# A change to a kernel

A Trainium2 kernel in raw Bass. Each change is traced through the code before it is run; then its result is given, and at the end why.

## The inputs

From the reference program:

~~~python
D_MODEL = 1024
BATCH = 1
SEQ = 512
DEPTH = 1
A_HEADS = 8
A_KV_HEADS = 2
A_HEAD_DIM = 64
IDX_HEADS = 8
IDX_DIM = 64
TOPK_MAX = 256
B_HEADS = 8
B_HEAD_DIM = 64
A_WIDTH = A_HEADS * A_HEAD_DIM
B_WIDTH = B_HEADS * B_HEAD_DIM
MIX_WIDTH = A_WIDTH + B_WIDTH
A_KV_WIDTH = A_KV_HEADS * A_HEAD_DIM
IDX_Q_WIDTH = IDX_HEADS * IDX_DIM
IN_SPLITS = (A_WIDTH, A_KV_WIDTH, A_KV_WIDTH, IDX_Q_WIDTH, IDX_DIM, IDX_HEADS,
             B_WIDTH, B_WIDTH, B_WIDTH, B_HEADS)
IN_COLS = sum(IN_SPLITS)
Q_BLOCK = 128
N_GROUPS = 4
EXPERTS_PER_GROUP = 8
N_EXPERTS = N_GROUPS * EXPERTS_PER_GROUP
TOPK_EXPERT = 2
D_FF_EXPERT = D_MODEL // 4
N_MOD = 6
EPS = 1e-6
GRID_W = 64
CTX_LEN = 256
N_ADA = 6
DIFF_HEADS = 8
DIFF_DH = 64
Q_W = 2 * DIFF_HEADS * DIFF_DH
K_W = 2 * DIFF_HEADS * DIFF_DH
V_W = DIFF_HEADS * 2 * DIFF_DH
ATTN_OUT = V_W
Q_BLK = 128
ROPE_BASE = 10000.0
SGU_CHUNK = 128
SGU_GROUPS = 8
SGU_W = 1024
SGU_GROUP_W = SGU_W // SGU_GROUPS
Z_W = 2 * SGU_W
PEER_HEADS = 8
def setup_inputs(seed=0):
    out = dict(first_inputs(seed))
    for name, value in second_inputs(seed + 1).items():
        if name != "x":
            out[name + "_2"] = value
    return out
def setup_inputs(seed=0):
    import zlib
    import numpy as np
    out = dict(_drawn_inputs(seed))
    spreads = {}
    factors = {'g_out_a': 6.637,
     'g_out_b': 6.79,
     'g_ffn': 6.056,
     'b_group': 8.0,
     'b_router': 6.998,
     'g_final': 3.298,
     'g_pre_mix_2': 6.171,
     'g_post_mix_2': 8.0,
     'g_pre_ffn_2': 2.774,
     'g_post_ffn_2': 64.0,
     'b_gate_2': 8.0,
     'lambda_q1_2': 4.559,
     'lambda_k1_2': 3.015,
     'lambda_q2_2': 8.0,
     'lambda_k2_2': 8.0,
     'subln_g_2': 50.168,
     'sgu_ln_g_2': 21.702,
     'sgu_ln_b_2': 21.769,
     'sgu_b_2': 21.757}
    for name, (base, spread) in spreads.items():
        noise = np.random.default_rng([zlib.crc32(name.encode()), seed]).standard_normal(out[name].shape)
        drawn = base * np.exp(spread * noise) if base else spread * noise
        out[name] = __import__('jax').numpy.asarray(drawn.astype(out[name].dtype))
    for name, factor in factors.items():
        out[name] = (out[name] * factor).astype(out[name].dtype)
    return out
~~~

## The kernel

This version passes the check below. Parts that the changes do not touch are left out, as marked.

~~~python
import math
from contextlib import ExitStack
import numpy as np
import concourse.bass as bass
import concourse.mybir as mybir
F32 = mybir.dt.float32
F32R = mybir.dt.float32r
U32 = mybir.dt.uint32
BF16 = mybir.dt.bfloat16
ACT = mybir.ActivationFunctionType
ALU = mybir.AluOpType
AX = mybir.AxisListType
P = 128
SEQ, D = 512, 1024
CTX = 256
KC = D // P
TT = SEQ // P
BANK = 512
SLOTS, TILE = 4, 2048
EPS, LN_EPS = 1e-6, 1e-5
HEADS, DH = 8, 64
TOPK = min(256, SEQ // 4)
GROUPS, PER_GROUP = 4, 8
EXPERTS, FF = GROUPS * PER_GROUP, D // 4
HALF = P // 2
EXTRA = 2 * SEQ // HALF
STEPS = (EXPERTS + EXTRA) // 2
DOUBLES = EXPERTS - STEPS
NO_PICK = 2 * SEQ
DIFF_HEADS = 8
KEYS = CTX + SEQ
KT = KEYS // P
LAMBDA_INIT = 0.2
SGU_GROUPS = 8
PEER_HEADS, PEER_KEYS, PEER_TOPK = 8, 128, 16
LOW_ROWS = 32
PAIRS = PEER_HEADS * PEER_TOPK
BATCHES = PEER_KEYS // 2
SPAN = 64
DENSE = SEQ - P
CHOICE_LOOPS = (0, 3, 6, 8, 10)
ROW_SLOTS, MORE_SLOTS = 3, 7
EARLY_DOTS, GATE_DOTS = 50, 104
CHANGE_DOTS = GATE_DOTS + 4
QUARTERS = 4
MASKED, FILL, TAKEN = -1e30, -1e38, -3e38
TAKEN_BELOW = -2e38
AQ, IQ, BQ, BK, AK, IK = 0, 4, 8, 12, 16, 17
FM_CHUNKS = 18
SMALL = 144
G_MIX, G_OUT, G_FFN, G_FINAL, G_PRE_MIX, G_POST_MIX, G_PRE_FFN, G_POST_FFN = range(0, 64, 8)
B_GATE, SUBLN, LAMBDA, N_VECS = 64, 80, 81, 85
N_MOD = 6 * KC
ADA_C, ADA_B1, ADA_B2, N_ADA = 0, 24, 24 + N_MOD, 24 + 2 * N_MOD
SHIFT_1, SCALE_1, GATE_1, SHIFT_2, SCALE_2, GATE_2 = range(0, N_MOD, KC)
STAGES = [("ada1", 8), ("in1", 11), ("out1", 4), ("z2", 8), ("gate2", 8), ("branch_sgu2", 4),
          ("qk2", 8), ("v2", 4), ("branch_attn2", 4), ("out2", 4), ("query", 8), ("peer", PEER_KEYS)]
FIRST = {}
N_TILES = 0
for _name, _n in STAGES:
    FIRST[_name] = N_TILES
    N_TILES += _n
COUNT = dict(STAGES)
MOD_SLOTS = 3
RSTD_BANK = 6
CUM_BANK = 0
SPANS = D // BANK
# ... lines 68 to 73 stand in the diff
    def __init__(self, sem, left):
        self.sem, self.left = sem, left
    def at(self, n):
        return self.sem, self.left + n
class Steps:
    def __init__(self, eng, sem):
        self.eng, self.sem, self.n = eng, sem, 0
    def __call__(self, ins):
        ins.then_inc(self.sem, 1)
        self.n += 1
        self.eng.wait_ge(self.sem, self.n)
def wait_tile(k, pe, n):
    pe.wait_ge(k.tile_loaded[n % SLOTS], 16 * (n // SLOTS + 1))
def slot(k, n):
    return k.ring[:, n % SLOTS, :]
def stream(k, sp, first, count):
    for n in range(first, first + count):
        sp.wait_ge(k.w_ready, split_number(n) + 1)
        sp.dma_start(slot(k, n + SLOTS), k.weights[n + SLOTS]).then_inc(k.tile_loaded[n % SLOTS], 16)
def split_number(n):
    return n - FIRST["in1"]
def parts(k, n):
    return k.w_hi[:, split_number(n) % 2], k.w_lo[:, split_number(n) % 2]
def wait_split(k, pe, n):
    pe.wait_ge(k.w_ready, split_number(n) + 1)
# ... lines 99 to 108 stand in the diff
    high_part(k, act, first + i + 1)
def low_parts(k, pool, first, count):
    for i in range(count):
        low_part(k, pool, first + i + 1)
def split_products(k, out, hi, lo, x_hi, x_lo, start, stop):
    k.nc.tensor.matmul(out, hi, x_hi, start=start, stop=False)
    k.nc.tensor.matmul(out, hi, x_lo, start=False, stop=False)
    return k.nc.tensor.matmul(out, lo, x_hi, start=False, stop=stop)
def split_stage(k, source):
    nc = k.nc
    high = k.activation_high
    turn, k.activations = k.activations, k.activations + 1
    with nc.Block(no_gpsimd_drain=True) as block:
        @block.scalar
        def _(act):
            for c in range(KC):
                nc.scalar.activation(k.h_hi[:, c], source[:, c], ACT.Copy).then_inc(high, 1)
        @block.vector
        def _(dve):
            for c in range(KC):
                dve.wait_ge(high, KC * turn + c + 1)
                nc.vector.tensor_tensor(k.h_lo[:, c], source[:, c], k.h_hi[:, c].bitcast(F32), ALU.subtract)
def stage_loads(k, count):
    earlier, k.stage_load_count = k.stage_load_count, k.stage_load_count + 16 * count
    return k.stage_loaded, earlier
def start_stage(k):
    nc = k.nc
    tile_used, cond_ready, rows_copied, turned, diagonal_ready = (
        k.sem(f"ada_{s}") for s in ("tile_used", "cond_ready", "rows_copied", "turned", "diagonal_ready"))
    squared, summed, totalled, rooted, _ = k.norm_sems
    n1 = COUNT["ada1"]
    assert n1 == 2 * SLOTS
    per_span = BANK // P
    order = (0, 2, 1, 3, 4, 6, 5, 7)
    by_tensor, by_vector = (0, 1, 4, 5), (2, 3, 6, 7)
    rows = k.ada_rows
    square, sums, acc = k.proj[:, 0:KC], k.proj[:, KC], k.proj[:, KC + 1:KC + 3]
    diagonal = k.proj[:, KC + 3].rearrange("p (t n) -> p t n", t=TT)
    root, rstd = k.proj[:, KC + 4, 0:TT], k.proj[:, KC + 5, 0:TT]
    mod_bank, sum_bank = 2, 3
    products = 4
    with nc.Block(no_gpsimd_drain=True) as block:
        @block.sync
        def _(sp):
            for n in order[:SLOTS]:
                sp.dma_start(slot(k, n), k.weights[n]).then_inc(k.tile_loaded[n], 16)
            for i, n in enumerate(order):
                if n in by_tensor:
                    sp.wait_ge(tile_used, by_tensor.index(n) + 1)
                else:
                    sp.wait_ge(k.mod_summed, products * (by_vector.index(n) + 1))
                sp.dma_start(slot(k, n), k.weights[n + SLOTS]).then_inc(k.tile_loaded[n % SLOTS], 16)
                if i == SLOTS - 1:
                    for m in range(MOD_SLOTS):
                        load_mod_tile(k, sp, m)
        @block.scalar
        def _(act):
            act.dma_start(k.ada_vecs[:], k.d["ada_vecs"]).then_inc(k.moved, 16)
            act.dma_start(k.ident[:], k.d["ident"]).then_inc(k.moved, 16)
            k.moves = 2
            act.dma_start(k.vecs[:], k.d["vecs"]).then_inc(k.loaded, 16)
            act.dma_start(k.x[:], k.d["x"]).then_inc(k.loaded, 16)
# ... lines 171 to 184 left out
        def _(pool):
            low_part(k, pool, FIRST["in1"])
        @block.tensor
        def _(pe):
            def row_part(i):
                n = by_tensor[i]
                wait_tile(k, pe, n)
                for j in range(KC // 2):
                    kc = (n % 2) * (KC // 2) + j
                    mm = nc.tensor.matmul(k.psum[0:1, i // 2], k.cond[:, kc, 0:1], slot(k, n)[:, j * BANK:(j + 1) * BANK],
                                          start=kc == 0, stop=kc == KC - 1)
                mm.then_inc(tile_used, 1)
            def turn_row(b):
                span = by_tensor[2 * b] // 2
                pe.wait_ge(rows_copied, b + 1)
                for c in range(per_span):
                    at = span * per_span + c
                    mm = nc.tensor.matmul(k.psum[:, mod_bank, at:at + 1], rows[0:1, b, c * P:(c + 1) * P], k.ident[0:1, 0:1],
                                          start=True, stop=True)
                mm.then_inc(turned, 1)
            def turn_sum(b):
                span = by_vector[2 * b] // 2
                pe.wait_ge(k.mod_summed, 2 * products * (b + 1))
                for c in range(per_span):
                    at = span * per_span + c
                    mm = nc.tensor.matmul(k.psum[:, mod_bank, at:at + 1], acc[:, b, c * P:(c + 1) * P], k.ones[:, 0:1], start=True, stop=True)
# ... lines 211 to 229 left out
        def _(dve):
            step = k.vstep
            def sum_part(i):
                n, b = by_vector[i], i // 2
                dve.wait_ge(k.tile_loaded[n % SLOTS], 16 * (n // SLOTS + 1))
                for j in range(KC // 2):
                    kc, weights = (n % 2) * (KC // 2) + j, slot(k, n)[:, j * BANK:(j + 1) * BANK]
# ... lines 237 to 264 left out
            step(nc.vector.tensor_tensor(k.mod1[:, 0:4 * per_span], k.psum[:, mod_bank, 0:4 * per_span],
# ... lines 266 to 292 left out
def mod_turn(k, pe, spans, first_unit, u, bank):
    buffers = k.mod_acc.shape[1]
    span = [i for i, vectors in enumerate(spans) for _ in vectors][u]
    pe.wait_ge(k.mod_used, 2 * (span + 1) + (0 if first_unit == 0 else EARLY_MOD_TILES))
    for m in range(BANK // P):
        at = u * (BANK // P) + m
        mm = k.nc.tensor.matmul(k.psum[:, bank, at:at + 1], k.mod_acc[:, u % buffers, m * P:(m + 1) * P], k.ones[:, 0:1],
                                start=True, stop=True)
    mm.then_inc(k.mod_turned, 1)
def chunk_products(k, pe, out, tiles, c, source, done):
    n = tiles + c // 2
    hi, lo = parts(k, n)
    wait_split(k, pe, n)
    for kc in range(KC):
        at = ((c % 2) * KC + kc) * P
        mm = split_products(k, out, hi[:, at:at + P], lo[:, at:at + P], source[0][:, kc], source[1][:, kc], kc == 0, kc == KC - 1)
    mm.then_inc(done, 1)
def row_products(k, pe, outs, tiles, tokens, done, free=None, between=None):
    for i in range(2):
        wait_split(k, pe, tiles + i)
        hi, lo = parts(k, tiles + i)
        for t, out in enumerate(outs):
            if i == 0 and free is not None:
                free(t)
            for j in range(KC // 2):
                kc, columns = i * (KC // 2) + j, slice(j * BANK, (j + 1) * BANK)
                x_hi, x_lo = tokens(t, kc)
                mm = split_products(k, out, x_hi, x_lo, hi[:, columns], lo[:, columns], kc == 0, kc == KC - 1)
            mm.then_inc(done, 1)
        if i == 0 and between is not None:
            between()
def token_parts(k, t, kc):
    return k.h_hi[:, kc, t * P:(t + 1) * P], k.h_lo[:, kc, t * P:(t + 1) * P]
def in_projection_stage(k):
    nc = k.nc
    done, copied, rows_done = (k.sem(f"in1_{s}") for s in ("done", "copied", "rows_done"))
    at_vector, at_scalar = k.forget_sems
    consts_loaded, earlier_consts = k.loaded, 32
    loaded, earlier_loads = stage_loads(k, 1)
    first = FIRST["in1"]
    n_fm = FM_CHUNKS // 2
    scaled = k.norm_sems[4]
    norm, k.norms = k.norms, k.norms + 1
    high_turn, k.activations = k.activations, k.activations + 1
    assert norm == 0 and high_turn == 0
    gain, shift = k.mod1[:, SCALE_1:SCALE_1 + KC], k.mod1[:, SHIFT_1:SHIFT_1 + KC]
    units, mod_bank = sum(len(vectors) for vectors in EARLY_SPANS), 4 + TT - 1
    with ExitStack() as scope:
        w_small = scope.enter_context(nc.sbuf_tensor("w_small", [P, KC, SMALL], F32))
        b_row = k.pick_weight[:].rearrange("p a b -> p (a b)")
        spare = k.o[:].rearrange("p t d -> p (t d)")
        tri = spare[:, 0:TILE].rearrange("p (t n) -> p t n", t=TT)
        k.head_raw = spare[:, TILE:TILE + HEADS * P].rearrange("p (h n) -> p h n", h=HEADS)
        k.slope_raw = spare[:, TILE + HEADS * P:TILE + HEADS * P + SEQ]
        log_f = spare[:, TILE + HEADS * P + SEQ:2 * TILE].rearrange("p (t n) -> p t n", t=TT)
        z, (mag, e) = k.small[:, :, 136:144], (k.squares[:, :, i] for i in range(2))
        def used(i):
            return (done, 2 * (i + 1)) if i < n_fm else (rows_done, 1 + TT * (i - n_fm + 1))
        with nc.Block(no_gpsimd_drain=True) as block:
            @block.sync
            def _(sp):
                sp.dma_start(w_small[:], k.d["w_small"]).then_inc(loaded, 16)
                n = MOD_SLOTS
                for i in range(n_fm + 2):
                    stream(k, sp, first + i, 1)
                    while n < min(EARLY_MOD_TILES, MOD_SLOTS + 3 * (i + 1)):
                        load_mod_tile(k, sp, n)
                        n += 1
                    if i == n_fm:
                        assert n == EARLY_MOD_TILES and EARLY_MOD_TILES % MOD_SLOTS == 0
                        sp.dma_start(b_row, k.d["b_forget"][0].partition_broadcast(P)).then_inc(consts_loaded, 16)
                        sp.wait_ge(k.mod_used, EARLY_MOD_TILES - MOD_SLOTS + 1)
                        sp.dma_start(tri, k.d["tri"]).then_inc(consts_loaded, 16)
                        sp.wait_ge(k.mod_used, EARLY_MOD_TILES - MOD_SLOTS + 2)
                        sp.dma_start(k.head_raw, k.d["head_rows"]).then_inc(consts_loaded, 16)
# ... lines 368 to 374 stand in the diff
                hi, lo = parts(k, first)
                for kc in range(KC):
                    pe.wait_ge(k.low_ready, kc + 1)
                    for c in range(2):
                        at = (c * KC + kc) * P
                        mm = split_products(k, k.psum[:, c], hi[:, at:at + P], lo[:, at:at + P], k.h_hi[:, kc], k.h_lo[:, kc],
                                            kc == 0, kc == KC - 1)
                        if kc == KC - 1:
                            mm.then_inc(done, 1)
                for c in range(2, FM_CHUNKS):
# ... lines 385 to 392 stand in the diff
                def sum_log_f():
                    pe.wait_ge(consts_loaded, earlier_consts + 64)
                    pe.wait_ge(copied, FM_CHUNKS)
                    pe.wait_ge(at_vector, 3)
                    for t in range(TT):
                        nc.tensor.matmul(k.psum[:, CUM_BANK], log_f[:, t], tri[:, t], start=t == 0, stop=t == TT - 1)
                pe.wait_ge(loaded, earlier_loads + 16)
                pe.wait_ge(copied, FM_CHUNKS - 2)
                pe.wait_ge(k.shifted, KC)
                for t in range(TT):
                    for kc in range(KC):
# ... lines 404 to 409 stand in the diff
            def _(act):
                for c in range(KC):
                    act.wait_ge(scaled, c + 1)
                    nc.scalar.activation(k.h_hi[:, c], k.h[:, c], ACT.Identity, bias=shift[:, c:c + 1]).then_inc(k.activation_high, 1)
                for c in range(FM_CHUNKS):
                    if c % 2 == 0:
                        next_high(k, act, first, c // 2, used)
                    if 4 <= c < 4 + KC:
                        act.wait_ge(k.low_ready, c - 3)
                        nc.scalar.activation(k.h[:, c - 4], k.h[:, c - 4], ACT.Identity, bias=shift[:, c - 4:c - 3]).then_inc(k.shifted, 1)
                    act.wait_ge(done, c + 1)
                    query = c < IQ or BQ <= c < BK
                    nc.scalar.activation(k.proj[:, c], k.psum[:, c % 4], ACT.Copy, scale=DH ** -0.5 if query else 1.0).then_inc(
                        copied, 1)
                next_high(k, act, first, n_fm, used)
                act.wait_ge(at_vector, 1)
                nc.scalar.activation(e, mag, ACT.Exp, scale=-1.0).then_inc(at_scalar, 1)
                act.wait_ge(at_scalar, 1)
                nc.scalar.activation(e, e, ACT.Ln, bias=1.0).then_inc(at_scalar, 1)
                next_high(k, act, first, n_fm + 1, used)
            @block.vector
            def _(dve):
                def make_low(c):
                    dve.wait_ge(k.activation_high, c + 1)
                    nc.vector.scalar_tensor_tensor(k.h_lo[:, c], k.h[:, c], shift[:, c:c + 1], k.h_hi[:, c].bitcast(F32), ALU.add,
                                                   ALU.subtract).then_inc(k.low_ready, 1)
                for c in range(KC):
                    nc.vector.scalar_tensor_tensor(k.h[:, c], k.x[:, c], gain[:, c:c + 1], k.psum[:, RSTD_BANK], ALU.mult, ALU.mult).then_inc(
                        scaled, 1)
                    if c >= 1:
# ... lines 440 to 446 stand in the diff
                                        k.ada_vecs[:, ADA_B1 + at:ADA_B1 + at + single], ALU.add).then_inc(k.vstep.sem, 1)
                per = BANK // P
                both = k.psum[:, mod_bank, single:single + 4 * KC].rearrange("p (s v m) -> p v s m", v=2, m=per)
                for v in range(2):
                    nc.vector.tensor_tensor(k.mod2[:, v, 0:2 * KC].rearrange("p (s m) -> p s m", m=per), both[:, v],
                                            k.ada_vecs[:, ADA_B2:ADA_B2 + 2 * KC].rearrange("p (s m) -> p s m", m=per),
                                            ALU.add).then_inc(k.vstep.sem, 1)
                k.vstep.n += 3
                dve.wait_ge(k.vstep.sem, k.vstep.n)
                dve.sem_inc(k.mod_read, 1)
                fold(k, k.mod1[:, SCALE_2:SCALE_2 + KC], G_FFN, 1.0)
                fold(k, k.mod2[:, 0, SCALE_1:SCALE_1 + KC], G_PRE_MIX, 1.0)
                fold(k, k.mod2[:, 1, SCALE_1:SCALE_1 + KC], G_PRE_MIX, 1.0)
                k.vstep(nc.vector.memset(log_f, 0.0))
                dve.wait_ge(consts_loaded, earlier_consts + 64)
                dve.wait_ge(rows_done, 1)
                for i in range(2):
                    k.vstep(nc.vector.tensor_copy(k.small[:, 2 * i:2 * i + 2], k.psum[:, 2 + i, 0:2 * SMALL].rearrange(
                        "p (t n) -> p t n", t=2)))
                k.vstep(nc.vector.tensor_tensor(z, z, b_row.unsqueeze(1).broadcast_to([P, TT, HEADS]), ALU.add))
                nc.vector.scalar_tensor_tensor(mag, z, -1.0, z, ALU.mult, ALU.max).then_inc(at_vector, 1)
                dve.wait_ge(at_scalar, 2)
                for row in (0, LOW_ROWS):
                    nc.vector.scalar_tensor_tensor(log_f[:, :, row:row + HEADS], z, 0.0, e, ALU.min, ALU.subtract).then_inc(at_vector, 1)
                for t in range(TT):
                    dve.wait_ge(rows_done, 1 + TT + t + 1)
                    nc.vector.tensor_copy(k.v_b[:, t], k.psum[:, 4 + t])
def head_half(chunk_view, half):
    return chunk_view[half * DH:(half + 1) * DH]
def attention_stage(k):
    nc = k.nc
    square_done, scored, maxed, exped, turned, turned_copied, weighed, out_copied, masks_ready = (
        k.sem(f"attn_{s}") for s in ("square_done", "scored", "maxed", "exped", "turned", "turned_copied", "weighed", "out_copied",
                                     "masks_ready"))
    pair_high, pair_low = k.pair_sems
    index_done, relued, added = (k.sem(f"index_{s}") for s in ("done", "relued", "added"))
    at_vector, at_scalar = k.forget_sems
    loaded, earlier_loads = stage_loads(k, 1)
    index_pairs = HEADS // 2
    per_pair = TT - 1
    index_units = [(q, i) for q in range(index_pairs) for i in range(1, TT)]
    pairs = [(a, g) for a in (1, 0) for g in range(HEADS // 2)]
    units = [(p, i) for p in range(len(pairs)) for i in range(TT)]
    n = len(units)
    first_sparse = n // 2
    choices = TOPK // 8 * 2
    per_unit = choices // first_sparse
    assert choices == per_unit * first_sparse
    DEEP = 3
    def heads(p):
        a, g = pairs[p]
        return (g, g + HEADS // 2) if a == 0 else (2 * g, 2 * g + 1)
    def sources(q):
        if q < index_pairs:
            return (k.proj[:, IQ + q], slice(0, SEQ)), (k.proj[:, IK], slice(SEQ, 2 * SEQ))
        a, g = pairs[q - index_pairs]
        query, key = (AQ + g, AK) if a == 0 else (BQ + g, BK + g)
        return (k.proj[:, query], slice(0, SEQ)), (k.proj[:, key], slice(SEQ, 2 * SEQ))
    with ExitStack() as scope:
        def sb(name, shape, kind=F32):
            return scope.enter_context(nc.sbuf_tensor(name, shape, kind))
        spare, used = k.h[:].rearrange("p c n -> p (c n)"), [0]
# ... lines 509 to 516 left out
        pairs_hi, pairs_lo = (sb(f"attn_pairs_{part}", [P, 2, 2 * SEQ], F32R) for part in ("hi", "lo"))
# ... lines 518 to 520 left out
        with nc.Block(no_gpsimd_drain=True) as block:
# ... lines 522 to 525 left out
            def _(pe):
                def index_score(v):
# ... lines 528 to 535 left out
                    hi, lo = pairs_hi[:, q % 2], pairs_lo[:, q % 2]
                    for step, (stationary, moving) in enumerate(((hi, hi), (hi, lo), (lo, hi))):
# ... lines 538 to 541 left out
                def score(u):
                    p, i = units[u]
# ... lines 544 to 552 left out
                    hi, lo = pairs_hi[:, (index_pairs + p) % 2], pairs_lo[:, (index_pairs + p) % 2]
                    for step, (stationary, moving) in enumerate(((hi, hi), (hi, lo), (lo, hi))):
# ... lines 555 to 572 left out
                def turn(u):
                    i = units[u][1]
# ... lines 575 to 582 left out
                def weigh(u):
                    p, i = units[u]
# ... lines 585 to 604 left out
            def _(dve):
                def maxima(u):
                    w = P * (units[u][1] + 1)
# ... lines 608 to 610 left out
                def normalise(u):
                    p, i = units[u]
# ... lines 613 to 654 left out
                nc.vector.scalar_tensor_tensor(low, k.psum[LOW_ROWS:LOW_ROWS + HEADS, CUM_BANK], -1.0, low.bitcast(F32), ALU.mult,
                                               ALU.subtract).then_inc(at_vector, 1)
# ... lines 657 to 669 left out
                        mark_chosen()
                    if t < n:
                        maxima(t)
                    if t < first_sparse:
                        for c in range(per_unit):
                            choose(per_unit * t + c)
                    if t > DEEP:
                        normalise(t - DEEP - 1)
            @block.gpsimd
            def _(pool):
                for q in range(index_pairs + len(pairs)):
                    for s, (source, at_columns) in enumerate(sources(q)):
                        pool.wait_ge(pair_high, 2 * q + s + 1)
                        nc.gpsimd.tensor_tensor(pairs_lo[:, q % 2, at_columns], source, pairs_hi[:, q % 2, at_columns].bitcast(F32),
                                                ALU.subtract).then_inc(pair_low, 1)
            @block.scalar
            def _(act):
                def split(q):
                    if 2 <= q < index_pairs + 2:
                        act.wait_ge(index_done, per_pair * (q - 1))
                    if q >= index_pairs + 2:
                        act.wait_ge(scored, TT * (q - index_pairs - 1))
                    for source, at_columns in sources(q):
                        nc.scalar.activation(pairs_hi[:, q % 2, at_columns], source, ACT.Copy).then_inc(pair_high, 1)
                def relu(v):
                    w = P * (index_units[v][1] + 1)
                    act.wait_ge(index_done, v + 1)
                    if v >= 2:
                        act.wait_ge(added, 2 * (v - 1))
                    nc.scalar.activation(probs[:, v % 2, :, 0:w], k.psum[:, index_bank(v):index_bank(v) + 2, 0:w], ACT.Relu).then_inc(relued, 1)
                def exp(u):
                    w = P * (units[u][1] + 1)
                    act.wait_ge(maxed, u + 1)
                    if u == 0:
                        act.wait_ge(added, 2 * len(index_units))
                    if u >= DEEP:
                        act.wait_ge(turned, u - DEEP + 1)
                    for j in range(2):
                        v = 2 * u + j
                        nc.scalar.activation(probs[:, u % DEEP, j, 0:w], k.psum[:, 2 * (u % 2) + j, 0:w], ACT.Exp, bias=neg_max[:, v:v + 1],
                                             accum_out=total[:, v:v + 1]).then_inc(exped, 1)
                def copy_turned(u):
                    w = P * (units[u][1] + 1)
                    act.wait_ge(turned, u + 1)
                    if u >= 2:
                        act.wait_ge(weighed, u - 1)
                    nc.scalar.activation(probs_t[:, u % 2, :, 0:w], k.psum[:, 4:6, 0:w], ACT.Copy).then_inc(turned_copied, 1)
                def square(u):
                    p, i = units[u]
                    a = pairs[p][0]
                    act.wait_ge(out_copied, u + 1)
                    if u >= 2:
                        act.wait_ge(square_done, 2 * (u - 1))
                    for j, h in enumerate(heads(p)):
                        at = a * HEADS * DH + h * DH
                        nc.scalar.activation(squared[:, u % 2, j], k.o[:, i, at:at + DH], ACT.Square,
                                             accum_out=k.squares[:, i, a, h:h + 1]).then_inc(square_done, 1)
                split(0)
                nc.scalar.activation(k.neg_cum[:], k.psum[:, CUM_BANK], ACT.Copy, scale=-1.0).then_inc(at_scalar, 1)
                split(1)
                for v, (q, i) in enumerate(index_units):
                    relu(v)
# ... lines 732 to 744 stand in the diff
        Again(sem, n) for sem in (scored, maxed, turned, turned_copied, weighed, out_copied)]
def head_norm_stage(k, name, groups, gain, squares, gain_scale=1.0):
    nc = k.nc
    std_ready, scaled, turned, copied, rooted = k.head_norm_sems
    turn, k.head_norms = k.head_norms, k.head_norms + 1
    high = k.activation_high
    high_turn, k.activations = k.activations, k.activations + 1
    width = D // groups
    with ExitStack() as scope:
        total = scope.enter_context(nc.sbuf_tensor(f"{name}_total", [P, TT, groups], F32))
        rstd = scope.enter_context(nc.sbuf_tensor(f"{name}_rstd", [P, TT, groups], F32))
        gains = scope.enter_context(nc.sbuf_tensor(f"{name}_gains", [P, KC], F32))
        with nc.Block(no_gpsimd_drain=True) as block:
            @block.vector
            def _(dve):
                step = k.vstep
                step(nc.vector.tensor_scalar(gains[:], gain, gain_scale, None, ALU.mult))
                if squares.shape[-1] > 1:
                    step(nc.vector.tensor_reduce(total[:], squares, AX.X, ALU.add))
                else:
                    step(nc.vector.tensor_copy(total[:], squares.rearrange("p t g n -> p t (g n)")))
                nc.vector.tensor_scalar(total[:], total[:], 1.0 / width, EPS, ALU.mult, ALU.add).then_inc(std_ready, 1)
                dve.wait_ge(rooted, turn + 1)
                step(nc.vector.reciprocal(rstd[:], total[:]))
                for t in range(TT):
                    rows = k.o[:, t].rearrange("p (g n) -> p g n", g=groups)
                    nc.vector.tensor_tensor(rows, rows, rstd[:, t].unsqueeze(2).broadcast_to([P, groups, width]),
                                            ALU.mult).then_inc(scaled, 1)
                for c in range(KC):
                    dve.wait_ge(high, KC * high_turn + c + 1)
                    nc.vector.scalar_tensor_tensor(k.h_lo[:, c], k.psum[:, c % 4], gains[:, c:c + 1], k.h_hi[:, c].bitcast(F32), ALU.mult,
                                                   ALU.subtract).then_inc(copied, 1)
            @block.tensor
            def _(pe):
                pe.wait_ge(scaled, TT * turn + TT)
                for c in range(KC):
                    if c >= 4:
                        pe.wait_ge(copied, KC * turn + c - 3)
                    for t in range(TT):
                        mm = nc.tensor.transpose(k.psum[:, c % 4, t * P:(t + 1) * P], k.o[:, t, c * P:(c + 1) * P], k.ident[:])
                    mm.then_inc(turned, 1)
            @block.scalar
            def _(act):
                act.wait_ge(std_ready, turn + 1)
                nc.scalar.activation(total[:], total[:], ACT.Sqrt).then_inc(rooted, 1)
                for c in range(KC):
                    act.wait_ge(turned, KC * turn + c + 1)
                    nc.scalar.activation(k.h_hi[:, c], k.psum[:, c % 4], ACT.Copy, scale=gains[:, c:c + 1]).then_inc(high, 1)
def out_projection_stage(k):
    nc = k.nc
    done, added, squared, summed, biased, scaled = (k.sem(f"out1_{n}") for n in ("done", "added", "squared", "summed", "biased", "scaled"))
    consts, earlier_consts = stage_loads(k, 6)
    first = FIRST["out1"]
    n = GROUPS + EXPERTS
    def used(i):
        return (done, 2 * (i + 1))
    with ExitStack() as scope:
        def sb(name, shape):
            return scope.enter_context(nc.sbuf_tensor(name, shape, F32))
        w_route, w_scaled, b_route = sb("w_route", [P, KC, n]), sb("w_route_scaled", [P, KC, n]), sb("b_route", [P, n])
        spare = k.o[:].rearrange("p t d -> p (t d)")
        shift_rows, square = spare[:, 0:D].rearrange("p (c n) -> p c n", c=KC), spare[:, D:2 * D].rearrange("p (r n) -> p r n", r=2)
        sums, before = spare[:, 2 * D:2 * D + SEQ], spare[:, 3 * D:3 * D + P]
        with nc.Block(no_gpsimd_drain=True) as block:
# ... lines 809 to 820 left out
            def _(pool):
                low_parts(k, pool, first, COUNT["out1"])
# ... lines 823 to 882 left out
def first_of_largest(k, sb, name, values, n, prio):
# ... lines 884 to 888 left out
    step(nc.vector.tensor_tensor(less[:], values, top[:].unsqueeze(2).broadcast_to(shape), ALU.subtract))
# ... lines 890 to 906 left out
def route_stage(k):
# ... lines 908 to 917 left out
    with ExitStack() as scope:
# ... lines 919 to 934 left out
        with nc.Block(no_gpsimd_drain=True) as block:
# ... lines 936 to 943 left out
            def _(dve):
# ... lines 945 to 968 left out
                nc.vector.tensor_tensor(delta[:], top2[:], top1[:], ALU.subtract).then_inc(at_vector, 1)
# ... lines 970 to 986 left out
                step(nc.vector.tensor_tensor(base[:], total, sums[0][:, PAD:], ALU.subtract))
                step(nc.vector.scalar_tensor_tensor(base[:], base[:], float(E - 1), k.iota_row[:, 0:E], ALU.add, ALU.subtract))
# ... lines 989 to 1260 left out
def qk_stage(k):
# ... lines 1262 to 1264 left out
    first = FIRST["qk2"]
    n = 2 * KC
    units, mod_bank, first_unit = len(LATE_SPANS), 6, sum(len(vectors) for vectors in EARLY_SPANS)
    mod_tiles = 2 * units
# ... lines 1269 to 1271 left out
    with ExitStack() as scope:
# ... lines 1273 to 1277 left out
        with nc.Block(no_gpsimd_drain=True) as block:
# ... lines 1279 to 1291 left out
            def _(pool):
                for i in range(KC):
                    low_part(k, pool, first + i + 1)
                    if 1 <= i <= 2:
                        for c in range((i - 1) * KC // 2, i * KC // 2):
                            pool.wait_ge(ctx_high, c + 1)
                            nc.gpsimd.tensor_tensor(k.ctx_lo[:, c], k.h_ctx[:, c], k.ctx_hi[:, c].bitcast(F32), ALU.subtract).then_inc(
                                ctx_low, 1)
            @block.tensor
            def _(pe):
# ... lines 1302 to 1308 left out
                for c in range(n):
# ... lines 1310 to 1321 left out
                    if c >= 2:
                        for u in range(summed(c - 3) // 2, summed(c - 2) // 2):
                            mod_turn(k, pe, LATE_SPANS, first_unit, u, mod_bank)
# ... lines 1325 to 1345 left out
            def _(dve):
# ... lines 1347 to 1357 left out
                dve.wait_ge(k.mod_turned, first_unit + units)
                k.vstep(nc.vector.tensor_tensor(k.mod2[:, 0, GATE_1:N_MOD], k.psum[:, mod_bank, 0:4 * KC],
# ... lines 1360 to 1363 left out
def values_stage(k):
    nc = k.nc
    done, copied = k.sem("v2_done"), k.sem("v2_copied")
    first = FIRST["v2"]
    def used(i):
        return (done, KT * (i + 1))
    with nc.Block(no_gpsimd_drain=True) as block:
# ... lines 1371 to 1374 left out
        def _(pool):
            low_parts(k, pool, first, 4)
# ... lines 1377 to 1396 left out
def combine_projection_stage(k):
# ... lines 1398 to 1402 left out
    first = FIRST["z2"]
# ... lines 1404 to 1412 left out
    with ExitStack() as scope:
# ... lines 1414 to 1420 left out
        with nc.Block(no_gpsimd_drain=True) as block:
# ... lines 1422 to 1430 left out
            def _(pool):
                low_parts(k, pool, first, 8)
            @block.tensor
            def _(pe):
# ... lines 1435 to 1461 left out
                hi, lo = parts(k, first)
                for kc in range(KC):
                    pe.wait_ge(low, kc + 1)
                    for c in range(2):
                        at = (c * KC + kc) * P
                        mm = split_products(k, k.psum[:, z_banks[c]], hi[:, at:at + P], lo[:, at:at + P], k.h_hi[:, kc], k.h_lo[:, kc],
# ... lines 1468 to 1482 left out
            def _(dve):
# ... lines 1484 to 1512 left out
                def make_low(c):
                    dve.wait_ge(high, c + 1)
                    nc.vector.scalar_tensor_tensor(k.h_lo[:, c], z[:, c], shift[:, c:c + 1], k.h_hi[:, c].bitcast(F32), ALU.add,
                                                   ALU.subtract).then_inc(low, 1)
# ... lines 1517 to 1562 left out
def sgu_gates_stage(k, early):
# ... lines 1564 to 1570 left out
    first = FIRST["gate2"]
# ... lines 1572 to 1589 left out
    with nc.Block(no_gpsimd_drain=True) as block:
# ... lines 1591 to 1608 left out
        def _(pool):
            low_parts(k, pool, first, ALL // 2)
# ... lines 1611 to 1673 left out
        def _(dve):
# ... lines 1675 to 1683 left out
            for t in range(TT):
                step(nc.vector.tensor_scalar(vz[:, t], vz[:, t], moments[:, t, 0:1], std[:, t:t + 1], ALU.subtract, ALU.mult))
# ... lines 1686 to 1695 left out
            for g in range(SGU_GROUPS):
                dve.wait_ge(*u_high.at(g + 1))
                nc.vector.tensor_tensor(u_lo[:, g], k.u[:, g], u_hi[:, g].bitcast(F32), ALU.subtract).then_inc(u_low.sem, 1)
# ... lines 1699 to 1720 left out
def diff_attention_stage(k):
# ... lines 1722 to 1727 left out
    units = [(i, h) for h in range(DIFF_HEADS) for i in range(TT)]
# ... lines 1729 to 1732 left out
    n = len(units)
    DEEP = 3
    HALF_KEYS = KEYS // 2
    with ExitStack() as scope:
# ... lines 1737 to 1742 left out
        with nc.Block(no_gpsimd_drain=True) as block:
            @block.tensor
            def _(pe):
                def score(u, j):
                    i, h = units[u]
# ... lines 1748 to 1751 left out
                    hi, lo = (head_half(part[:, h % 2], j) for part in (pairs_hi, pairs_lo))
                    queries = slice(KEYS + i * P, KEYS + (i + 1) * P)
                    split_products(k, k.psum[:, 2 * j, :], hi[:, queries], lo[:, queries], hi[:, 0:BANK], lo[:, 0:BANK], True, True)
                    split_products(k, k.psum[:, 2 * j + 1, 0:KEYS - BANK], hi[:, queries], lo[:, queries], hi[:, BANK:KEYS],
                                   lo[:, BANK:KEYS], True, True).then_inc(scored, 1)
# ... lines 1757 to 1765 left out
                def weigh(u):
                    h = units[u][1]
# ... lines 1768 to 1786 left out
            def _(dve):
# ... lines 1788 to 1801 left out
                def copy_out(u):
                    i, h = units[u]
# ... lines 1804 to 1809 left out
                step(nc.vector.tensor_tensor(neg_lam[:], lam_exp[:, 1:2], lam_exp[:, 0:1], ALU.subtract))
                step(nc.vector.tensor_scalar(neg_lam[:], neg_lam[:], LAMBDA_INIT, None, ALU.subtract))
# ... lines 1812 to 1819 left out
            def _(pool):
                for h in range(DIFF_HEADS):
                    for s, (source, at_columns) in enumerate(sources(h)):
                        pool.wait_ge(pair_high, earlier_parts + 2 * h + s + 1)
                        nc.gpsimd.tensor_tensor(pairs_lo[:, h % 2, at_columns], source, pairs_hi[:, h % 2, at_columns].bitcast(F32),
                                                ALU.subtract).then_inc(pair_low, 1)
            @block.scalar
            def _(act):
# ... lines 1828 to 1841 left out
                def copy_turned(u):
                    for half in range(2):
                        act.wait_ge(turned, 2 * u + half + 1)
                        if u >= 2:
                            act.wait_ge(weighed, u - 1)
                        nc.scalar.activation(probs_t[:, u % 2, half * HALF_KEYS:(half + 1) * HALF_KEYS],
                                             k.psum[:, 4 + half, 0:HALF_KEYS], ACT.Copy).then_inc(turned_copied, 1)
# ... lines 1849 to 1852 left out
                def square(u):
                    i, h = units[u]
# ... lines 1855 to 1859 left out
                for t in range(n + DEEP + 2):
                    if t < n:
                        exp(t)
                        i, h = units[t]
                        if i == 1 and 1 <= h < DIFF_HEADS - 1:
                            split(h + 1)
                    if 2 <= t < n + 2:
                        copy_turned(t - 2)
                    if t > DEEP + 1:
                        square(t - DEEP - 2)
def mix_query_stage(k, mix, tail, choice):
# ... lines 1871 to 1879 left out
    first, first_out, first_query = FIRST["branch_attn2"], FIRST["out2"], FIRST["query"]
# ... lines 1881 to 1910 left out
    with nc.Block(no_gpsimd_drain=True) as block:
# ... lines 1912 to 1920 left out
        def _(pool):
            low_parts(k, pool, first, KC + 8)
        @block.tensor
        def _(pe):
# ... lines 1925 to 1934 left out
            for c in range(KC):
                if c >= 4:
                    pe.wait_ge(*y_copied.at(c - 3))
                hi, lo = parts(k, first_out + c // 2)
                wait_split(k, pe, first_out + c // 2)
                for kc in range(KC):
# ... lines 1941 to 1943 left out
                    mm = split_products(k, k.psum[:, 4 + c % 4], hi[:, at:at + P], lo[:, at:at + P], hi_parts[:, kc], lo_parts[:, kc],
# ... lines 1945 to 1953 left out
            hi, lo = parts(k, first_query)
            wait_split(k, pe, first_query)
            for kc in range(KC):
                pe.wait_ge(*input_low.at(kc + 1))
                for c in range(2):
                    at = (c * KC + kc) * P
                    mm = split_products(k, k.psum[:, 2 + c], hi[:, at:at + P], lo[:, at:at + P], hi_parts[:, kc], lo_parts[:, kc],
# ... lines 1961 to 1982 left out
        def _(dve):
            dve.wait_ge(k.moved, 16 * earlier_moves)
            for c in range(KC):
# ... lines 1986 to 1990 left out
                nc.vector.tensor_tensor(lo_parts[:, c], k.u[:, c], hi_parts[:, c].bitcast(F32), ALU.subtract).then_inc(mixed_low.sem, 1)
# ... lines 1992 to 2011 left out
            def low(c):
                dve.wait_ge(*input_high.at(c + 1))
                nc.vector.scalar_tensor_tensor(lo_parts[:, c], y[:, c], shift[:, c:c + 1], hi_parts[:, c].bitcast(F32), ALU.add,
                                               ALU.subtract).then_inc(input_low.sem, 1)
# ... lines 2016 to 2070 left out
def split_high(k, act, m, r):
    n = FIRST["peer"] + r
    act.wait_ge(k.tile_loaded[n % SLOTS], (m - r) * (16 // SLOTS) + 16 * (n // SLOTS + 1))
    k.nc.scalar.activation(parts(k, n)[0], slot(k, n), ACT.Copy).then_inc(k.w_high, 1)
def split_low(k, eng, m):
    n = FIRST["peer"] + m
    hi, lo = parts(k, n)
    eng.wait_ge(k.w_high, split_number(n) + 1)
    eng.tensor_tensor(lo, slot(k, n), hi.bitcast(F32), ALU.subtract).then_inc(k.w_ready, 1)
# ... lines 2080 to 2116 left out
def wait_parts(k, eng, m):
    eng.wait_ge(k.w_ready, m + (split_number(FIRST["peer"]) + 1))
def refill(k, sp, m, r):
# ... lines 2120 to 2122 left out
    sp.dma_start(slot(k, n), source).then_inc(k.tile_loaded[n % SLOTS], 16)
# ... lines 2124 to 2150 left out
def peer_choice_stage(k):
# ... lines 2152 to 2157 left out
    H, K = PEER_HEADS, PEER_TOPK
    with ExitStack() as scope:
# ... lines 2160 to 2162 left out
        top, index_u, index = sb("sub_top", [P, 2 * H, K]), sb("sub_index_u", [P, 2 * H, K], U32), sb("sub_index", [P, 2 * H, K])
# ... lines 2164 to 2169 left out
        with nc.Block(no_gpsimd_drain=True) as block:
# ... lines 2171 to 2190 left out
            def _(dve):
# ... lines 2192 to 2229 left out
                for t in range(TT):
                    best_of(t, [k.scores[:, t, c] for c in range(2 * H)], lambda j: top[:, j], lambda j: index_u[:, j])
                    step(nc.vector.tensor_copy(index[:], index_u[:]))
# ... lines 2233 to 2244 left out
                    for s, at in ((0, place_a), (1, place_b)):
# ... lines 2246 to 2250 left out
                        lists = index[:].rearrange("p (h s) n -> p h s n", s=2)
# ... lines 2252 to 2257 left out
                    nc.vector.tensor_tensor(expo[:], best[:], best[:, :, 0:1].broadcast_to([P, H, K]), ALU.subtract).then_inc(ready, 1)
# ... lines 2259 to 2318 left out
def peer_tail_stage(k, tail):
# ... lines 2320 to 2383 left out
    def each_step(eng, step, peeled=0):
        for b in range(peeled):
            step(b, b)
        with eng.Fori(peeled // SLOTS, loops) as g:
# ... lines 2388 to 2391 left out
    with nc.Block(no_gpsimd_drain=True) as block:
# ... lines 2393 to 2447 left out
        def _(dve):
# ... lines 2449 to 2462 left out
            def low(b, r):
                dve.wait_ge(a_high, b + 1)
                nc.vector.tensor_tensor(a_lo[:, r % 2].rearrange(flat), hid[:, r % 2], a_hi[:, r % 2].rearrange(flat).bitcast(F32),
                                        ALU.subtract).then_inc(a_ready, 1)
# ... lines 2467 to 2646 left out
def build(nc, d):
    with ExitStack() as whole:
# ... lines 2649 to 2674 left out
        k.w_high, k.w_ready = k.sem("tile_high"), k.sem("tile_split")
# ... lines 2676 to 2685 left out
        with ExitStack() as main:
            (k.x,) = place(main, x=[P, KC, SEQ])
            k.ada_vecs, k.cond = place(main, ada_vecs=[P, N_ADA], cond=[P, KC, 3])
            with ExitStack() as scope:
                k.o, k.squares = place(scope, o=[P, TT, D], squares=[P, TT, 2, HEADS])
                with ExitStack() as attention:
                    k.proj, k.v_b, k.small = place(attention, proj=[P, FM_CHUNKS, SEQ], v_b=[P, TT, HEADS * DH], small=[P, TT, SMALL])
# ... lines 2693 to 2774 left out
def pack_weights(i):
# ... lines 2776 to 2783 left out
    put("in1", FM_CHUNKS // 2, token_major(bv))
# ... lines 2785 to 2875 left out
~~~

## The check

Each version is built for the chip and then run in the instruction-level simulator with its race detector on. The run must end, and the outputs must be finite and agree with the reference within bounds. A version can fail by a data race, a semaphore race, a deadlock, NaN or inf, wrong values, a read of memory that it has not written, or a refusal by the build. The simulator fills memory that was never written with NaN and refuses most reads of bytes that still belong to an earlier tile. The race detector takes semaphore waits and drains, with what follows from them, as order. Queue order serves between TensorE's matmuls and transposes, except in the row-tile case below; on another engine it does not order a compute instruction's write after an earlier compute instruction's read, whatever the distance. It also counts as data races, when nothing orders them, two engines on one PSUM bank and 32-partition quadrant, reads included; two matmuls from different row tiles of one tiling mode into one bank and quadrant; and two Pool instructions in which different Q7 cores both read or both write the same 16 partitions, the cores being counted from each operand's start partition. A wait on an engine's compute instruction covers its earlier compute instructions. Most reads of SBUF or PSUM bytes last written under another tensor's name are refused, padding included.

## Change 1, to the kernel above

~~~diff
--- before.py
+++ after.py
@@ -68,6 +68,8 @@
 EARLY_SPANS = [(0,)] * (4 * SPANS) + [(1, 2)] * (2 * SPANS)
 LATE_SPANS = [(1,)] * (4 * SPANS)
 EARLY_MOD_TILES = 2 * len(EARLY_SPANS)
+SUMMED_FIRST = (0, 4, 7, 11, 14, 17, 19, 21, 22, 24)
+TURN_AFTER = (2, 3, 4, 5, 6, 7, 8, 10, 12, 13, 14, 15, 16, 17)
 class Core:
     pass
 class Again:
@@ -99,10 +101,10 @@
 def high_part(k, act, n):
     wait_tile(k, act, n)
     k.nc.scalar.activation(parts(k, n)[0], slot(k, n), ACT.Copy).then_inc(k.w_high, 1)
-def low_part(k, pool, n):
+def low_part(k, eng, n):
     hi, lo = parts(k, n)
-    pool.wait_ge(k.w_high, split_number(n) + 1)
-    k.nc.gpsimd.tensor_tensor(lo, slot(k, n), hi.bitcast(F32), ALU.subtract).then_inc(k.w_ready, 1)
+    eng.wait_ge(k.w_high, split_number(n) + 1)
+    eng.tensor_tensor(lo, slot(k, n), hi.bitcast(F32), ALU.subtract).then_inc(k.w_ready, 1)
 def next_high(k, act, first, i, used):
     if i > 0:
         act.wait_ge(*used(i - 1))
@@ -368,7 +370,7 @@
                         sp.dma_start(k.slope_raw, k.d["slope_pos"]).then_inc(consts_loaded, 16)
             @block.gpsimd
             def _(pool):
-                low_parts(k, pool, first, n_fm + 2)
+                low_part(k, pool, first + n_fm + 2)
             @block.tensor
             def _(pe):
                 wait_split(k, pe, first)
@@ -385,8 +387,8 @@
                     if c >= 4:
                         pe.wait_ge(copied, c - 3)
                     chunk_products(k, pe, k.psum[:, c % 4], first, c, (k.h_hi, k.h_lo), done)
-                    if c >= FM_CHUNKS - units:
-                        mod_turn(k, pe, EARLY_SPANS, 0, c - (FM_CHUNKS - units), mod_bank)
+                    if c in TURN_AFTER:
+                        mod_turn(k, pe, EARLY_SPANS, 0, TURN_AFTER.index(c), mod_bank)
                 def free(t):
                     if 4 + t == mod_bank:
                         pe.wait_ge(k.mod_read, 1)
@@ -404,6 +406,8 @@
                         mm = nc.tensor.matmul(k.psum[:, 2 + t // 2, (t % 2) * SMALL:(t % 2 + 1) * SMALL],
                                               k.h[:, kc, t * P:(t + 1) * P], w_small[:, kc], start=kc == 0, stop=kc == KC - 1)
                 mm.then_inc(rows_done, 1)
+                for u in range(len(TURN_AFTER), units):
+                    mod_turn(k, pe, EARLY_SPANS, 0, u, mod_bank)
                 row_products(k, pe, [k.psum[:, 4 + t] for t in range(TT)], first + n_fm, lambda t, kc: token_parts(k, t, kc), rows_done, free,
                              sum_log_f)
             @block.scalar
@@ -440,7 +444,10 @@
                         make_low(c - 1)
                 make_low(KC - 1)
                 for i in range(EARLY_MOD_TILES):
+                    if i in SUMMED_FIRST:
+                        low_part(k, nc.vector, first + 1 + SUMMED_FIRST.index(i))
                     mod_sum(k, dve, EARLY_SPANS, 0, 0, i)
+                low_part(k, nc.vector, first + len(SUMMED_FIRST))
                 dve.wait_ge(k.mod_turned, units)
                 at, single = GATE_1, 4 * KC
                 nc.vector.tensor_tensor(k.mod1[:, at:at + single], k.psum[:, mod_bank, 0:single],
@@ -732,13 +739,13 @@
                     if i == 1 and q >= 1:
                         split(q + 1)
                 for t in range(n + DEEP + 2):
+                    if 2 <= t < n + 2:
+                        copy_turned(t - 2)
                     if t < n:
                         exp(t)
                         p, i = units[t]
                         if i == 1 and p < len(pairs) - 1:
                             split(index_pairs + p + 1)
-                    if 2 <= t < n + 2:
-                        copy_turned(t - 2)
                     if t > DEEP + 1:
                         square(t - DEEP - 2)
     k.again = [Again(square_done, 2 * n), Again(exped, 2 * n)] + [
~~~

### Trace

1. The diff, hunk by hunk.
- Constants: `SUMMED_FIRST` (10 entries, last 24) and `TURN_AFTER` (14 entries).
- `low_part`: the subtract is issued on the passed `eng`; semaphores `w_high`, `w_ready`.
- `in_projection_stage`, Pool: only tile `first + n_fm + 2` remains.
- PE chunk loop: `mod_turn` follows chunks in `TURN_AFTER`; bank 7, `mod_used`, `mod_turned`.
- PE, after the `w_small` matmuls: the remaining `mod_turn` units.
- DVE: `low_part` calls placed among the `mod_sum` calls, plus one after the loop.
- `attention_stage`, ACT: `copy_turned(t - 2)` moves ahead of `exp(t)` and `split`.

2. Numbers. `SPANS` = 2, so `EARLY_SPANS` has 8 + 4 = 12 entries and `EARLY_MOD_TILES` = 24. `units` = 8·1 + 4·2 = 16. `n_fm` = 9, `mod_bank` = 7, `first` = 8, so `split_number(first + j)` = j. Unit to span: u = 0..7 gives span u; u = 8,9 span 8; 10,11 span 9; 12,13 span 10; 14,15 span 11.

3. Legality. `eng.tensor_tensor` on the Pool handle or on `nc.vector` with three SBUF operands starting at partition 0 has the same form as the one in `split_low`. Both inputs start in quadrant 0, so the quadrant hang clause does not apply. `eng.wait_ge` on `nc.vector` is a wait on the DVE queue. No space is added.

4. Which tiles get a low part? Before: `low_parts(k, pool, first, n_fm + 2)` covered j = 1..11. Now `for i in range(EARLY_MOD_TILES)` runs i = 0..23. Hits: i = 0→j 1, 4→2, 7→3, 11→4, 14→5, 17→6, 19→7, 21→8, 22→9. The entry 24 is never reached by the loop. After the loop, `first + len(SUMMED_FIRST)` is j = 10. Pool does j = 11. All eleven tiles are covered once, and `w_ready` ends at 12 as before, counting tile 0 from `start_stage`.

5. Does `w_ready` still count in tile order with two producers? Pool waits `w_high >= 12`, raised by `next_high(k, act, first, n_fm + 1, used)` with i = 10. That call first waits `used(9)` = `(rows_done, 1 + TT·1)` = 5. `rows_done` reaches 5 only after `row_products` pass i = 0, behind `wait_split(tiles + 0)` = `w_ready >= 10`. So Pool's increment follows tile 9's low part, and waits for values up to 10 are met only by DVE increments.

6. The wait for 11. It appears twice: `wait_split(k, pe, tiles + 1)` for j = 10, and `stream` for n = first + 10, `sp.wait_ge(k.w_ready, 11)`. The eleventh increment is meant to be DVE's tile 10. Can Pool's tile 11 increment arrive unordered with it? The chain to Pool's increment is: `rows_done >= 5` ← PE pass i = 0, in which `free(3)` (4 + 3 == `mod_bank`) executes `pe.wait_ge(k.mod_read, 1)` before the matmuls whose last increment makes 5. On DVE, `dve.sem_inc(k.mod_read, 1)` comes after `dve.wait_ge(k.vstep.sem, k.vstep.n)`, which waits on three adds issued after `low_part` for j = 10. A wait on an engine's compute instruction covers its earlier compute instructions, so tile 10's subtract and increment are complete. A second link exists on ACT: `act.wait_ge(at_vector, 1)` precedes the i = 10 `next_high` and waits on a later DVE instruction. Value 11 has one possible source.

7. Can DVE's tile 10 deadlock? It waits `w_high >= 11`, from `next_high(..., n_fm, used)`, which waits `used(8)` = `(done, 18)` and stands before `act.wait_ge(at_vector, 1)`. `done` = 18 needs chunk 17, which needs `w_ready >= 9` (tile 8, DVE at i = 21) and the turns before it. Neither `mod_read` nor `rows_done` lies on that path.

8. DVE and PE interlock, low side. Tile j's low part needs its high part, `next_high` i = j − 1, waiting `done >= 2(j − 1)`, meaning chunks up to 2j − 3. Turns issued before chunk 2j − 3 need `mod_used >= 2(span + 1)`; DVE has issued `SUMMED_FIRST[j − 1]` sums by then.
- j = 1: no `done` wait; ACT's earlier `scaled` waits are met by earlier DVE lines.
- j = 2: chunks 0, 1, no turn.
- j = 3: chunk 3 follows u0, need 2, have 7.
- j = 4: chunk 5 follows u2, need 6, have 11.
- j = 5: chunk 7 follows u4, need 10, have 14.
- j = 6: chunk 9 follows u6, need 14, have 17.
- j = 7: chunk 11 follows u7, need 16, have 19.
- j = 8: chunk 13 follows u8, need 18, have 21.
- j = 9: chunk 15 follows u10 (span 9), need 20, have 22.
- j = 10: chunk 17 follows u12 (span 10), need 22, have 24.
ACT's position for `next_high` i also needs `done >= 2i`, the same bound. Every row has margin.

9. Sum side: accumulator reuse. `mod_sum` and the size of `k.mod_acc` are left out, so the wait that frees buffer `u % buffers` cannot be read. What the printed lines give is the demand: between the low parts of j and j + 1, PE can run through chunk 2j + 1 and its turn. Before tile 2 (4 sums, units 0–1), u0 and u1 can turn after chunks 2 and 3. Before tile 4 (11 sums, units to 5), turns reach u5. Before tile 7 (19 sums, span 9 begun, units 10, 11), turns reach u9 after chunk 13, but u8 needs only 18. Before tile 9 (22 sums, units to 11), chunks reach 17. Sums 22, 23 (units 14, 15) come after tile 9, with u12 and u13 needing 22. Two buffers or more would satisfy each row.

10. SP interlock. After `stream` i (needs low j = i), mod tiles load up to 3 + 3(i + 1): 3 at start, then 6, 9, 12, 15, 18, 21, 24 for i = 0..6. Before low j, DVE consumes `SUMMED_FIRST[j − 1]` tiles, available from stream j − 1: j = 2 needs 4 of 9, j = 4 needs 11 of 15, j = 6 needs 17 of 21, j = 7 needs 19 of 24. Conversely, weight tile j is loaded by stream j − 4, behind mod loads up to index 3(j − 3) − 1 that need about 3(j − 4) sums (`load_mod_tile` is left out): j = 9 needs 15, has 22. At i = 9 the `mod_used >= 22, 23` waits follow low 9 with no further blocker.

11. Late turns. u14 and u15 need `mod_used >= 24`, issued before DVE's tile 10 wait. PE reaches them after `copied >= 16` and `shifted >= 8`, both ACT lines inside the chunk loop. DVE reads bank 7 only after `mod_turned >= 16`; PE rewrites it after `mod_read`. Each turn matmul is a single `start=True, stop=True` group on its own column, and the Trainium skill's page "PSUM — Partial Sum Buffer" states that such a start clears bits, not data.

12. Buffers for the moved subtract. `w_lo[:, j % 2]` was last read by PE for tile j − 2; the high part of j waited `used(j − 2)`, and DVE waits on that high part. The ring slot is refilled only after `w_ready >= j + 1`. Pool's write of `w_lo[:, 1]` for j = 11 follows tile 9's reads through `rows_done >= 5`. The removed Pool block took only `w_high` waits with it, all reissued by `low_part`.

13. ACT reorder. `copy_turned(t - 2)` waits `turned >= t − 1` and `weighed >= t − 3`. Turning unit t − 2 needs `exp(t − 2)`, already issued. PE's loop order is left out. The printed constraint: `split(index_pairs + p + 1)` sits at t = 4p + 1 and serves `score(4p + 4)`; the copy now ahead of it needs the turn of unit 4p − 1, five units earlier. `score(t)` precedes `exp(t)` without needing ACT's trip t. The copy keeps its own waits on `probs_t` and banks 4, 5, and `exp` keeps `maxed` and `turned`.

14. Weighing. No printed line yields a race, a cycle or a skipped tile. The riskiest new access is the `w_ready >= 11` wait with increments from two engines; it is closed by `pe.wait_ge(k.mod_read, 1)` in `free` ahead of `rows_done` = 5, and by `act.wait_ge(at_vector, 1)`. The residual risk is a deadlock through the unprinted `mod_sum` buffer wait or PE order in attention. The forecast is a pass.

Verdict before the run: it passes the check (chance of passing: 80 in 100).

### Result

The version failed with a semaphore race.

~~~text
SemaphoreRace: DVE (I-1157) increments semaphore 126:tile_split from 1 to 2 and is not ordered after SP (I-257)'s wait for it >= 1, which can be met by Pool (I-103) (incremented it to 1) and also by this update: on hardware the wait may pass after either.
~~~

## Trying a fix

The message says that SP's wait for `tile_split` (`k.w_ready`) >= 1 can be met by Pool's increment to 1 or by DVE's increment from 1 to 2. Pool's is tile 0's `low_part` in `start_stage`; SP's wait is the first `stream` of `in_projection_stage`. DVE's is tile 1's, set off by `low_part(k, nc.vector, ...)` at i = 0. That call waits only for `w_high` >= 2, which ACT raises without waiting for Pool's subtract. Before the change Pool made both increments in order. DVE needs an order after Pool's first increment; one wait ahead of the sum loop supplies it for SP's and PE's waits alike. The handover back at tile 11 is already ordered: ACT waits for `at_vector` >= 1, raised after tile 10's low part, before the high part on which Pool waits.

~~~diff
--- before.py
+++ after.py
@@ -444,4 +444,5 @@
                         make_low(c - 1)
                 make_low(KC - 1)
+                wait_split(k, dve, first)
                 for i in range(EARLY_MOD_TILES):
                     if i in SUMMED_FIRST:
~~~

`wait_split(k, dve, first)` makes DVE wait for `w_ready` >= 1, so every DVE increment follows the Pool increment that the waits for 1 count; later ones follow it in DVE order. Pool's tile 0 subtract needs only `w_high` >= 1, so no cycle is seen. What remains is what the first fault may have hidden: the left-out buffer wait in `mod_sum` and the attention order after the ACT swap. Both look sound, so a pass is likely. Chance of passing: 85 in 100.

The patched version passed the check.

The pass confirms the repair, a cure: the first low part on DVE now comes after Pool's for tile 0. It was not run on a chip. DVE can no longer run ahead of Pool's first subtract. "Both look sound" in the forecast rests on left-out lines, of `mod_sum` and of PE's order in attention. The run accepts those hunks together and does not prove the ACT swap alone.

## Why change 1 failed

An increment that a wait did not count is safe after that wait, or after the increments it counted. DVE's increment for tile 1 was ordered neither after SP's wait for 1 nor after Pool's increment for tile 0.

A chip is exposed in the bad order (not run): SP refills `slot(k, n + SLOTS)`, the slot Pool is still reading, and PE's `wait_split(k, pe, first)` admits an unfinished `w_lo[:, 0]`.

The trace in hindsight. Step 5 went wrong. It asked "Does `w_ready` still count in tile order with two producers?", examined only Pool's increment for tile 11, and closed with "waits for values up to 10 are met only by DVE increments". That is false for the value 1. Step 4 had already written "counting tile 0 from `start_stage`", where the printed producer is Pool. There were two handovers, and only the later one was traced. The j = 1 row of step 8, "no `done` wait", showed that no `done` wait, and so no link to Pool through PE's `wait_split(k, pe, first)`, precedes DVE's first increment. Step 12's "took only `w_high` waits with it" missed that the removed block also carried the single-engine order behind tile 0. Step 14 therefore named the wrong riskiest wait, and its "No printed line yields a race" is false. Apart from this fault, step 9's "units to 11" before tile 9 is also false: 22 sums complete span 10 and so reach units 12 and 13, as its own "u12 and u13 needing 22" implies. Its "turns reach u5" before tile 4 is false too: u5 belongs to span 5 and needs 12 sums, and only 11 stand before that low part. The counts of steps 2, 6 and 8 recount correctly, and the patched version keeps those lines.

To carry over. When the increments of a counting semaphore move to another engine, list the producer of every value, including those raised in an earlier stage, and find at each change of producer what orders the new engine's first increment after the old engine's last, or else after every wait that counts only the old engine's increments.
